# A change to a kernel

A Trainium2 kernel in raw Bass. Each change is traced through the code before it is run; then its result is given, and at the end why.

## The inputs

From the reference program:

~~~python
D_MODEL = 1024
BATCH = 1
SEQ = 512
DEPTH = 2
N_MEM = 256
EPS = 1e-6
SC_WIDTH = D_MODEL // 2
SC_GROUPS = 8
CONV_K = 3
POOL_WIDTH = D_MODEL // 2
POOL_WINDOWS = (2, 4, 8, 16)
POOL_GROUP = POOL_WIDTH // len(POOL_WINDOWS)
EVEN_IN = 3 * SC_WIDTH + POOL_WIDTH
EVEN_MIX = SC_WIDTH + POOL_WIDTH
ML_HEADS = 4
ML_HEAD_DIM = 128
ML_WIDTH = ML_HEADS * ML_HEAD_DIM
ML_CHUNK = 64
MLA_HEADS = 8
QK_NOPE = 64
QK_ROPE = 32
V_DIM = 64
Q_LORA = 384
KV_LORA = 256
MLA_WIDTH = MLA_HEADS * V_DIM
Q_BLOCK = 128
ROPE_THETA = 10000.0
ODD_SIZES = (ML_WIDTH, ML_WIDTH, ML_WIDTH, ML_WIDTH, 2 * ML_HEADS, Q_LORA, KV_LORA, QK_ROPE)
ODD_SPLIT = tuple(int(v) for v in np.cumsum(ODD_SIZES)[:-1])
ODD_IN = sum(ODD_SIZES)
ODD_MIX = ML_WIDTH + MLA_WIDTH
XA_HEADS = 4
XA_HEAD_DIM = 128
XA_WIDTH = XA_HEADS * XA_HEAD_DIM
FFN_HIDDEN = ((8 * D_MODEL + 3 * 256 - 1) // (3 * 256)) * 256
N_EVEN = (DEPTH + 1) // 2
N_ODD = DEPTH // 2
D_MIX = D_MODEL
N_DIRS = 2
DN_HEADS = 4
DN_DK = 128
def setup_inputs(seed=0):
    out = dict(first_inputs(seed))
    for name, value in second_inputs(seed + 1).items():
        if name != "x":
            out[name + "_2"] = value
    return out
def setup_inputs(seed=0):
    import zlib
    import numpy as np
    out = dict(_drawn_inputs(seed))
    spreads = {}
    factors = {'norm_xattn_g': 4.639,
     'mem_norm_g': 3.179,
     'od_q_norm_g': 8.0,
     'od_kv_norm_g': 6.548,
     'ffn1_norm_2': 3.444,
     'dn_norm_2': 19.439,
     'hy_f_freq_2': 8.0,
     'hy_norm_2': 13.217,
     'ffn2_norm_2': 5.882,
     'final_norm_2': 8.42}
    for name, (base, spread) in spreads.items():
        noise = np.random.default_rng([zlib.crc32(name.encode()), seed]).standard_normal(out[name].shape)
        drawn = base * np.exp(spread * noise) if base else spread * noise
        out[name] = __import__('jax').numpy.asarray(drawn.astype(out[name].dtype))
    for name, factor in factors.items():
        out[name] = (out[name] * factor).astype(out[name].dtype)
    return out
~~~

## The kernel

This version passes the check below. Parts that the changes do not touch are left out, as marked.

~~~python
from contextlib import ExitStack
import numpy as np
import concourse.bass as bass
from concourse import mybir
ALU = mybir.AluOpType
ACT = mybir.ActivationFunctionType
AX = mybir.AxisListType
F32 = mybir.dt.float32
F32R = mybir.dt.float32r
P = 128
S = 512
TC = S // P
# ... lines 13 to 19 left out
EVEN_ORDER = [3, 2, 1, 0]
# ... lines 21 to 39 left out
        self.nb, self.kc, self.upb, self.bpu = nb, kc, upb, bpu
        self.layer, self.step = layer, step
        self.first = first
        self.hold = hold
        self.half = half
# ... lines 45 to 51 left out
def linear(name, nblocks, kc, upb=1, bpu=1, out="fm", **kw):
# ... lines 53 to 102 left out
    for st in stages:
        st.reader = reader
        if st.kind == "norm" and st.src == "X":
            reader = st
        st.plain = plain
        st.late = st.kind == "norm" and st.src == "X"
        st.fused = st.gain == "ffn1n0"
        st.own, st.early, st.turned = st.n, 0, 0
        plain += st.kind == "latent"
        if st.kind in ("norm", "rms"):
# ... lines 113 to 125 left out
        st.opens = st.kind == "linear" and prev is not None and prev.late
# ... lines 127 to 130 left out
        elif st.kind not in ("silu_qk", "rope", "net", "prep"):
# ... lines 132 to 134 left out
        st.next_unit = u
        st.u0, st.b0, st.h0, st.nrm, st.ffn = u, b, h, norms, ffns
        st.sq0, st.su0, st.sa0 = squared, summed, added
        st.paired = st.kind in ("norm", "rms") and st.src in ("X", "HY")
        st.alone = st.late and st.own == st.n
        st.nth = seen.get(st.kind, 0)
# ... lines 141 to 163 left out
    for n, st in enumerate([st for st in stages if st.frees]):
        st.nth_free, st.frees.freed_by = n, st
    hyenas = [st for st in stages if st.kind == "norm" and st.src == "HY"]
    for n, st in enumerate(hyenas):
        st.nrm_hy = n
        joined = stages[stages.index(st) + 1]
        joined.joins = st
        st.joined_by = joined
    for st in stages:
        st.n_blocks = b
        st.last = st.kind == "linear" and st.u0 + st.nu == u
# ... lines 175 to 179 left out
def units_plain(w, kc=None):
    kc = w.shape[0] // P
# ... lines 182 to 192 left out
def pack_weights(t, stages):
    even = [c * P for c in EVEN_ORDER]
    units = []
    for st in stages:
# ... lines 197 to 350 left out
def const_columns():
# ... lines 352 to 364 left out
    half = 16
    freq = (np.float32(10000.0) ** (-np.arange(half, dtype=np.float32) / np.float32(half))).astype(np.float32)
    parts = {"ident": ident, "invcnt": invcnt.reshape(P, -1), "mask": mask, "tri": tri, "rot": rot, "freq": freq[idx % half][:, None]}
# ... lines 368 to 372 left out
def build(nc, wall, xT, memT, params, consts, pos, poolw, params2, consts2, feats, decays, mats, filters, out):
# ... lines 374 to 379 left out
    with ctx:
        top = [(nc.sbuf_base + 255) // 256 * 256]
        def place(name, shape, dt=F32, at=None):
            size = 4 * int(np.prod(shape[1:]))
            size = (size + 31) // 32 * 32
            where = top[0] if at is None else at
            if at is None:
# ... lines 387 to 397 left out
        def sem(name):
            return ctx.enter_context(nc.semaphore(name))
# ... lines 400 to 414 left out
        T = place("T", [P, 2, S])
# ... lines 416 to 488 left out
        ACC = ctx.enter_context(nc.psum_tensor("ACC", [P, 4, S], F32))
        MIX = ctx.enter_context(nc.psum_tensor("MIX", [P, 4, S], F32))
# ... lines 491 to 626 left out
        kf_sp = sem("kf_sp")
        kf_ev = sem("kf_ev")
        kf_out = [sem(f"kf_out{i}") for i in range(2)]
        kf_back = [sem(f"kf_back{i}") for i in range(2)]
        kf_k = sem("kf_k")
        hy_so = sem("hy_so")
# ... lines 633 to 638 stand in the diff
        hy_y = sem("hy_y")
        hy_z = sem("hy_z")
        ml_scale = sem("ml_scale")
        def periods(eng, st, body):
            n = -(-st.nb // (2 * st.bpu))
            lo = 1 if st.opens else 0
# ... lines 645 to 668 left out
        follows_cross = lambda st: st.norm is not None and st.norm.feeder in crossed
# ... lines 670 to 675 left out
        for st in stages:
# ... lines 677 to 685 left out
        unrolled = lambda st: st.out == "even" or st.name in ("od_rest", "kv_nope", "kv_v")
        def blocks_back(eng, p, d):
            for b in range(4):
                rows = slice(32 * b, 32 * b + 32)
                src = blocks_out.rearrange("(d b p m) r x -> d b p r m x", d=2, b=4, p=2)[d, b, p]
                eng.dma_start((XI, XIT)[d][rows, d, 8 * p:8 * p + 8, rows], src).then_inc(solved_landed[p], 16)
        def cell_columns(k, heads):
            return (LN[:, k, :] if k else LN0[:]).rearrange("p (c h) -> p c h", c=TC)[:, :, heads[0]:heads[-1] + 1]
        def head_sums(h):
            return MIX[:, 2, :] if h < 3 else ACC[:, 3 if after_cells % 2 == 0 else 0, :]
# ... lines 696 to 701 stand in the diff
        def causal_turned(kc):
            return [MIX[:, 0, :], MIX[:, 1, 0:384], MIX[:, 0, 0:256], MIX[:, 1, 384:512]][kc]
        def done_after(st, i, j):
            n, add = unit_of(st, i, (j // st.bpu + 1) * st.upb)
            return n + add
# ... lines 707 to 742 left out
        BX = put("BX", [P, 32, 32])
# ... lines 744 to 751 left out
        ZS = put("ZS", [P, 2, 4, S])
# ... lines 753 to 758 left out
        ZT = place("ZT", [P, 4, S], at=raw_at + 4 * 16 * S)
# ... lines 760 to 766 left out
        FWK = place("FWK", [P, 2, 2, 2, 256], at=raw_at + 4 * (8 + 8 + 4) * S)
# ... lines 768 to 779 left out
        def _(sp):
# ... lines 781 to 786 left out
            def load(st, i, j):
# ... lines 788 to 793 left out
                cols = unit_tiles[n] * P
                sp.dma_start(RAW[n % 2][:, 0:cols], wall[bass.ds(n + add, 1), :, 0:cols])\
                    .then_inc(w_landed[n % 2], 16)
            for st in stages:
                if st.kind == "delta":
                    L = st.layer
                    for h in range(4):
                        sp.wait_ge(dn_at, 4 * L + h + 1)
                        for b in range(4):
                            rows = slice(32 * b, 32 * b + 32)
# ... lines 804 to 825 left out
        def _(pool):
# ... lines 827 to 831 left out
            for st in stages:
# ... lines 833 to 839 left out
                if st.kind == "delta":
                    l = st.layer
                    pool.wait_ge(block_done, st.b0)
                    pool.dma_start(FWK[:].rearrange("p a b c d -> p (a b c d)"), mats[:, 0:2048]).then_inc(kf_fwd, 16)
# ... lines 844 to 866 left out
                    pool.dma_start(FWK[:].rearrange("p a b c d -> p (a b c d)"), mats[:, 0:2048]).then_inc(hy_m, 16)
# ... lines 868 to 892 left out
        def _(pe):
            def three(out_ap, wh, wl, hh, hl, first, last):
                pe.matmul(out_ap, wh, hh, start=first, stop=False)
                pe.matmul(out_ap, wh, hl, start=False, stop=False)
                return pe.matmul(out_ap, wl, hh, start=False, stop=last)
            def keep_clock(bank, n):
                for _ in range(n):
                    pe.matmul(bank[:, 0:P], ONES[:], ONES[:], start=True, stop=True)
            def pe_linear(st):
# ... lines 902 to 904 left out
                def period(i):
# ... lines 906 to 913 left out
                    for j in in_period(st, i):
# ... lines 915 to 922 left out
                        for q in range(st.upb):
# ... lines 924 to 931 left out
                            if first_unit is False and isinstance(i, int) and n + add == 1:
# ... lines 933 to 973 left out
                            else:
                                for m in range(1 if st.half and isinstance(i, int) and i * bpp + j == st.nb - 1 else 2):
                                    if second_block and m == 1 and not st.norm.fused and not follows_cross(st):
                                        sum_paired(st.norm) if st.norm.alone else late_scale(st.norm)
                                    for k in ks:
# ... lines 979 to 982 left out
                                        if m == 0 and src_h is HH and not st.whole:
                                            pe.wait_ge(h_ready, st.hin + k + 1)
                                        if m == 0 and src_h is HIDH:
# ... lines 986 to 1007 left out
                        if st.out == "even" and (i, j) == (2, 0):
                            memory_sums()
                        if st.out == "even" and (i, j) == (3, 0):
# ... lines 1011 to 1016 left out
            def joined_opening(st, norm):
                def products(j, ms, ks):
                    bank, slot = 2 * ((st.b0 + j) % 2), (st.u0 + j) % 2
                    for k in ks:
                        for m in ms:
                            c0 = (2 * k + m) * P
                            last = three(ACC[:, bank + m, :], WH[slot][:, c0:c0 + P], WL[slot][:, c0:c0 + P], HH[:, k, :], HL[:, k, :],
# ... lines 1024 to 1040 left out
            def cells_opening(st):
                cell = st.hall - 4
                def products(j, ms, ks):
                    bank, slot = 2 * ((st.b0 + j) % 2), (st.u0 + j) % 2
                    for k in ks:
                        for m in ms:
                            c0 = (2 * k + m) * P
                            last = three(ACC[:, bank + m, :], WH[slot][:, c0:c0 + P], WL[slot][:, c0:c0 + P], HH[:, k, :], HL[:, k, :],
# ... lines 1049 to 1213 left out
            def pe_delta(st):
# ... lines 1215 to 1228 left out
                def products(h):
                    if h:
                        pe.wait_ge(dn_at, 4 * L + h)
                    for c in range(TC):
                        cs = slice(c * P, c * P + P)
                        mm = pe.matmul(ACC[:, 2 + c // 2, 256 * (c % 2):256 * (c % 2) + 256], DQ[:, 4 + h, cs],
                                       DQ[:, h:h + 5:4, cs], start=True, stop=True)
# ... lines 1236 to 1245 left out
                def joined(d, lev):
                    w = (32, 64)[lev]
                    return [(slice(o + w * d, o + w * d + w), slice(o + w - w * d, o + 2 * w - w * d)) for o in ((0, 64), (0,))[lev]]
                def columns(c, rows):
                    return slice(c * P + rows.start, c * P + rows.stop)
# ... lines 1251 to 1322 left out
                def output(p, s):
# ... lines 1324 to 1326 left out
                    if s:
                        for d in range(2):
                            for a in range(2):
                                h, b, cs = 2 * p + a, 2 * d + a, slice(at[d] * P, at[d] * P + P)
                                qe = E1[:, h, cs] if d == 0 else DQ[:, h, cs]
                                pe.matmul(MIX[:, 2 + a, cs], ST[:, (s - 1) % 2, b, :], qe, start=False, stop=False, skip_group_check=True)
                    pe.wait_ge(dn_ub, 8 * L + 4 * p + s + 1)
                    for d in range(2):
                        for a in range(2):
                            h, b, cs = 2 * p + a, 2 * d + a, slice(at[d] * P, at[d] * P + P)
                            mm = pe.matmul(MIX[:, 2 + a, cs], UB[:, b, :], AT[:, h, d, at[d], :], start=(s == 0 and d == 0),
# ... lines 1338 to 1340 left out
                def filters_made(o, q):
                    p, kc = q // 2, q % 2
                    bank = (ACC[:, 0:2], MIX[:, 2:4], MIX[:, 0:2], ACC[:, 2:4])[q]
# ... lines 1344 to 1352 left out
                    first = 1 + p + 2 * P * kc
                    for k in range(2):
                        mm = pe.matmul(bank[:, k, :], HD[:, first:first + 2 * P - 1:2], WF[:, o, k, :], start=True, stop=True)
                    mm.then_inc(kf_f, 1)
                def filter_spectrum(o, fc):
                    bank = (ACC, MIX)[fc]
# ... lines 1359 to 1362 left out
                    for cs in range(2):
                        for p in range(2):
                            for kc in range(2):
                                q = 2 * p + kc
                                src = FS0[:, cs, q, :] if o == 0 else FS1[:, q, :] if cs == 0 else (FS1A, FS1B)[q // 2][:, q % 2, :]
                                mm = pe.matmul(bank[:, 2 * cs + p, :], FWK[:, cs, p, kc, fc * P:fc * P + P], src,
# ... lines 1369 to 1451 left out
                def signal_turned(half):
                    for q in (2 * half, 2 * half + 1):
                        p, kc = q // 2, q % 2
                        for m in range(4):
                            first = p + 2 * P * kc
                            mm = pe.transpose(ACC[:, q, m * P:m * P + P], HY[:, m, first:first + 2 * P - 1:2], ident)
                    mm.then_inc(hy_zt, 1)
                def signal_spectrum(fc, p, css):
                    bank = (ACC, MIX)[fc]
                    for cs in css:
                        for kc in range(2):
                            mm = pe.matmul(bank[:, 2 * cs + p, :], FWK[:, cs, p, kc, fc * P:fc * P + P], ZT[:, 2 * p + kc, :],
# ... lines 1464 to 1481 left out
                pe.wait_ge(hy_ztc, 4 * L + 2)
                pe.wait_ge(hy_m, 16 * (L + 1))
                signal_spectrum(0, 1, (0, 1)).then_inc(hy_so, 1)
                pe.wait_ge(dn_oc, 4 * L + 4)
                head_scales(1, MIX[:, 0:2])
                signal_spectrum(0, 0, (0, 1)).then_inc(hy_sp, 1)
                signal_spectrum(1, 1, (1,))
                pe.wait_ge(t_ready, st.h0 + 4)
                signal_spectrum(1, 1, (0,)).then_inc(hy_so, 1)
                signal_spectrum(1, 0, (0, 1)).then_inc(hy_sp, 1)
# ... lines 1492 to 1501 left out
            def pe_hyena(st):
                L = st.layer
                def next_spectrum(n):
                    for m in range(4):
                        pe.wait_ge(hy_z, 8 * L + m + 1)
                        for q in (2, 3, 0, 1):
                            first = q // 2 + 2 * P * (q % 2)
# ... lines 1509 to 1527 stand in the diff
                            for p in range(2):
                                for cs in range(2):
                                    mm = pe.matmul(ACC[:, m, 256 * p:256 * p + 256], ZS[:, fc, 2 * p + cs, m * P:m * P + P],
                                                   INV[:, cs, p, fc, :], start=(fc == cs == p == 0), stop=(fc == 1 and cs == 1),
                                                   skip_group_check=True)
# ... lines 1533 to 1538 left out
            def pe_mla(st):
# ... lines 1540 to 1571 left out
                def output(h):
# ... lines 1573 to 1575 left out
                    rows = slice(64 * (h % 2), 64 * (h % 2) + 64)
# ... lines 1577 to 1645 left out
            for st in stages:
                {"linear": pe_linear, "norm": pe_norm, "rms": pe_norm, "mem": lambda st: None, "latent": lambda st: None,
                 "even": pe_even, "xattn": pe_xattn, "rope": lambda st: None, "mla": pe_mla, "mlstm": pe_mlstm,
                 "net": pe_net, "prep": pe_prep, "silu_qk": lambda st: None, "delta": pe_delta, "hyena": pe_hyena}[st.kind](st)
        @block.scalar
        def _(act):
            step = Steps(act, act_step)
            def split_hi(n, add, i, st=None):
# ... lines 1654 to 1658 left out
                cols = unit_columns(n, add, st)
                act.activation(WH[n % 2][:, 0:cols], RAW[n % 2][:, 0:cols], ACT.Copy).then_inc(w_hi, 1)
            def act_linear(st):
                def period(i):
                    for j in in_period(st, i):
                        b = i * (2 * st.bpu) + (st.b0 + j)
                        pair = (st.b0 + j) % 2
                        for q in range(st.upb):
                            if st.bpu == 1 or j % st.bpu == 0:
# ... lines 1668 to 1671 left out
                                if st.half and isinstance(i, int) and i == j == 0:
# ... lines 1673 to 1709 left out
                        if st.out == "nope":
                            act.wait_ge(unit_done, done_after(st, i, j))
                            dst = DEST[st.dest][0:64, 4 * j:4 * j + 4, :].rearrange("p (m e) n -> p m e n", e=2)
                            act.activation(dst[:, :, 1, :], ACC[64:128, 2 * pair:2 * pair + 2, :], ACT.Copy).then_inc(nope_copied, 1)
# ... lines 1714 to 1716 left out
                        if st.out in ("conv5", "conv3"):
                            act.wait_ge(block_done, b + 1)
                            for m in range(2):
                                ch = i * 4 + (2 * (st.first + j) + m)
                                dst = DEST[st.dest][:, bass.ds(ch, 1), :].rearrange("p a n -> p (a n)")
                                if st.out == "conv5":
                                    a = act.activation(dst, CVT[:, j, m, :], ACT.Copy,
# ... lines 1724 to 1729 left out
                        if st.out == "even" and j == 0:
# ... lines 1731 to 1733 left out
                            act.activation(EV_GC[:], ACC[:, 2 * pair, :], ACT.Copy).then_inc(ev_gc, 1)
# ... lines 1735 to 1739 left out
            def hi_chunks(h0, dests, width=S, first=0):
                for c, d in list(enumerate(dests))[first:]:
                    act.wait_ge(t_ready, h0 + c + 1)
                    act.activation(HH[:, d, 0:width], T[:, (h0 + c) % 2, 0:width], ACT.Copy).then_inc(h_hi, 1)
            def late_hi(st, first, end):
# ... lines 1745 to 1751 left out
                for c in range(first, end):
# ... lines 1753 to 1756 left out
                    if st.b0 == 0 and c == 2:
                        act.wait_ge(w_landed[0], 16)
                        act.activation(WH[0][:, 8 * P:], RAW[0][:, 8 * P:], ACT.Copy).then_inc(w_hi, 1)
                    act.activation(HH[:, slot_of(st, c), :], X[:, c, :], ACT.Copy, scale=gain_of(st, c)).then_inc(h_hi, 1)
# ... lines 1761 to 1772 left out
            def act_squares(st, first=None, end=None):
# ... lines 1774 to 1779 left out
                if st.paired:
                    for k in range((st.n - st.own) // 2 if first is None else first, st.n // 2 if end is None else end):
# ... lines 1782 to 1813 left out
            def act_even(st):
                act.wait_ge(unit_done, st.u0)
                for c in range(4):
                    act.wait_ge(block_done, st.b0 - 6 + 2 * c)
                    act.activation(HH[:, c, :], EV_YA[:, c, :], ACT.Copy).then_inc(h_hi, 1)
                hi_chunks(st.h0, range(8), first=4)
# ... lines 1820 to 1841 left out
            def copy_turned(st, h):
# ... lines 1843 to 1846 left out
                act.activation(XPT[:, h % 2, :, :], MIX[:, 0:2, :], ACT.Copy).then_inc(xs_copied, 1)
            def act_mem(st):
                act.wait_ge(mem_dve, 3)
                for c in range(KD):
                    act.wait_ge(slot_free, 7 * st.freed_by.nth_free + c // 2 + 1)
                    act.activation(mem_part(HH, c), MEM[:, c, :], ACT.Copy, scale=par(st.gain, c)).then_inc(h_hi, 1)
# ... lines 1853 to 1866 left out
            def act_latent(st):
                act.wait_ge(unit_done, st.next_unit)
                act.wait_ge(norm_done, st.plain + 1)
                for c in range(5):
                    act.activation(HH[:, c, :], OZ[:, c, :], ACT.Copy).then_inc(h_hi, 1)
            def memory_squares():
                act.wait_ge(side_landed, MEM_IN)
                for half in range(2):
                    a = act.activation(MSQ[:, 4 * half:4 * half + 4, :], MEM[:, 4 * half:4 * half + 4, :], ACT.Square)
# ... lines 1876 to 1914 left out
            def act_delta(st):
# ... lines 1916 to 1927 left out
                def copy_tokens(h):
# ... lines 1929 to 1931 left out
                    act.activation(DQ[:, 4 + h:9 + h:4, :], MIX[:, 0:2, :], ACT.Copy).then_inc(dn_kv, 1)
                def grown_keys(p, a):
# ... lines 1934 to 1938 left out
                    for d in range(2):
                        for c in range(TC):
                            k = act.activation(KG[:, a, d, c, :], DQ[:, 4 + h, c * P:c * P + P], ACT.Copy, scale=EG[:, d, c, h:h + 1])
                    k.then_inc(dn_kgd, 1)
                def copy_left(p, a, lev):
                    act.wait_ge(dn_y, 8 * L + 4 * p + 2 * lev + a + 1)
                    act.activation(YS[:, a].rearrange("p d c n -> p d (c n)"), ACC[:, 2 * a:2 * a + 2, :], ACT.Copy).then_inc(dn_yc, 1)
                def copy_keys(p, a):
                    act.wait_ge(dn_uw, 4 * L + 2 * p + a + 1)
                    act.activation(WT[:, 2 * p + a].rearrange("p d c n -> p d (c n)"), ACC[:, 2 * a:2 * a + 2, :], ACT.Copy,
                                   scale=-1.0).then_inc(dn_wt, 1)
                def copy_values(p, s):
# ... lines 1951 to 1955 left out
                    act.activation(SQ[:, 0, :], MIX[:, 0, :], ACT.Copy).then_inc(dn_ub, 1)
                def copy_out(p):
                    act.wait_ge(dn_o, 2 * L + p + 1)
                    for a in range(2):
                        act.activation(DQ[:, 8 + 2 * p + a, :], MIX[:, 2 + a, :], ACT.Copy).then_inc(dn_oc, 1)
                def keep_spectrum(o, fc):
                    act.wait_ge(kf_sp, 4 * L + 2 * o + fc + 1)
                    for i in range(2):
                        if o or fc:
                            act.wait_ge(kf_out[i], 64 * L + 16 * (2 * o + fc))
                        act.activation((SQ, T)[i][:], (ACC, MIX)[fc][:, 2 * i:2 * i + 2, :], ACT.Copy).then_inc(kf_ev, 1)
# ... lines 1967 to 2002 left out
                def head_hi(h):
                    act.wait_ge(t_ready, st.h0 + h + 1)
                    act.activation(HH[:, h, :], DQ[:, 8 + h, :], ACT.Copy).then_inc(h_hi, 1)
                def copy_signal(half):
                    act.wait_ge(hy_zt, 4 * L + 2 - half)
                    act.activation(ZT[:, 2 * half:2 * half + 2, :], ACC[:, 2 * half:2 * half + 2, :], ACT.Copy).then_inc(hy_ztc, 1)
# ... lines 2009 to 2034 left out
            def act_hyena(st):
                L = st.layer
                for o in range(2):
                    n = 2 * L + o
                    if o:
                        for half in (1, 0):
# ... lines 2041 to 2052 stand in the diff
                if st.step == 0:
                    return
                act.wait_ge(angle_ready, 2)
                act.activation(SIN[:], ANG[:, 2, :], ACT.Sin)
                act.activation(COS[:], ANG[:, 3, :], ACT.Sin).then_inc(rope_act, 1)
            def key_roped():
                act.wait_ge(rope_done, 1)
                act.activation(KM[64:96, :, :], SQ[0:32, 0, :].unsqueeze(1).to_broadcast([32, 8, S]), ACT.Copy).then_inc(rope_act, 1)
            def query_roped(m):
                act.wait_ge(rope_done, m + 2)
                for j in range(4):
                    a = act.activation(QM[64:96, 4 * m + j, :], QR[32 * j:32 * j + 32, m, :], ACT.Copy)
                a.then_inc(rope_act, 1)
            def act_mla(st):
                act.wait_ge(ml_columns, 1)
                act.activation(LA[:].rearrange("p a b -> p (a b)"), MIX[:, 3, 0:16], ACT.Copy)
# ... lines 2069 to 2090 left out
            def copy_causal(h, part):
# ... lines 2092 to 2095 left out
                act.activation(MPT[:, at:at + (512, 512, 256)[part]], MIX[:, (0, 1, 0)[part], 0:(512, 512, 256)[part]], ACT.Copy)\
                    .then_inc(ma_copied, 1)
            def act_mlstm(st):
# ... lines 2099 to 2120 left out
                hi_chunks(st.h0, range(4), first=2)
# ... lines 2122 to 2127 left out
            act.activation(PRE[:], ONES[:, 0:1], ACT.Copy)
            act.wait_ge(half_landed, 16)
            act.activation(WH[0][:, 0:8 * P], RAW[0][:, 0:8 * P], ACT.Copy).then_inc(half_hi, 1)
            for st in stages:
                {"linear": act_linear, "norm": act_norm, "rms": act_rms, "mem": act_mem, "latent": act_latent,
                 "even": act_even, "xattn": act_xattn, "rope": act_rope, "mla": act_mla, "mlstm": act_mlstm,
                 "net": act_net, "prep": act_prep, "silu_qk": act_silu_qk, "delta": act_delta, "hyena": act_hyena}[st.kind](st)
        @block.vector
        def _(v):
            step = Steps(v, dve_step)
            fin = Steps(v, fin_step)
            def split_lo(n, add, i, st=None):
                v.wait_ge(w_hi, n + add + 1)
                cols = unit_columns(n, add, st)
                v.tensor_tensor(WL[n % 2][:, 0:cols], RAW[n % 2][:, 0:cols], WH[n % 2][:, 0:cols], ALU.subtract).then_inc(w_lo, 1)
            def dve_linear(st):
                per = {"ffn": 2, "even": 7, "conv5": 14, "conv3": 6}.get(st.out, 0)
# ... lines 2145 to 2157 left out
                def period(i):
                    if not (st.opens and isinstance(i, int) and i == 0) and not unrolled(st):
                        step.n = i * per + n0
                    for j in in_period(st, i):
                        b = i * (2 * st.bpu) + (st.b0 + j)
                        pair = (st.b0 + j) % 2
                        for q in range(st.upb):
                            if st.bpu == 1 or j % st.bpu == 0:
# ... lines 2166 to 2168 left out
                                if st.half and isinstance(i, int) and i == j == 0:
# ... lines 2170 to 2200 left out
                        off = i * (2 * st.bpu) + (j + (st.first if st.out == "fm" else 0))
                        if st.out in ("conv5", "conv3"):
                            taps = (0, 1, 3, 4) if st.out == "conv5" else (0, 2)
                            mid = 2 if st.out == "conv5" else 1
                            cv = i * 2 + (12 * st.layer + (6 if st.out == "conv3" else 0) + st.first + j + 1)
# ... lines 2206 to 2210 left out
                            for k in taps:
                                for m in range(2):
                                    ch = i * 4 + (2 * (st.first + j) + m)
                                    sh = k - mid
                                    to = slice(max(0, -sh), S - max(0, sh))
                                    fr = slice(max(0, sh), S - max(0, -sh))
# ... lines 2217 to 2224 left out
                        elif st.out == "fm" and st.half and isinstance(off, int) and off == st.nb - 1:
# ... lines 2226 to 2265 left out
                        elif st.out == "ffn":
# ... lines 2267 to 2276 left out
                            v.tensor_tensor(HIDL[:, bass.ds(off, 1), :], T[:, j:j + 1, :], HIDH[:, bass.ds(off, 1), :],
                                            ALU.subtract).then_inc(hid_ready, 1)
# ... lines 2279 to 2281 left out
                        elif st.out == "even" and j == 0:
# ... lines 2283 to 2296 left out
                        elif st.out == "even":
# ... lines 2298 to 2312 left out
            def chunks(h0, n, produce, dests, width=S):
                for c in range(n + 1):
# ... lines 2315 to 2318 left out
                    if c:
                        v.wait_ge(h_hi, h0 + c)
                        v.tensor_tensor(HL[:, dests[c - 1], 0:width], T[:, (h0 + c - 1) % 2, 0:width],
                                        HH[:, dests[c - 1], 0:width], ALU.subtract).then_inc(h_ready, 1)
# ... lines 2323 to 2359 left out
            def late_chunks(st, first, end):
                for c in range(first, end):
                    if st.b0 == 0 and c == 2:
                        v.wait_ge(w_hi, 1)
                        v.tensor_tensor(WL[0][:, 8 * P:], RAW[0][:, 8 * P:], WH[0][:, 8 * P:], ALU.subtract).then_inc(w_lo, 1)
# ... lines 2365 to 2367 left out
                    v.scalar_tensor_tensor(HL[:, slot_of(st, c), :], X[:, c, :], gain_of(st, c), HH[:, slot_of(st, c), :], ALU.mult, ALU.subtract)\
                        .then_inc(h_ready, 1)
            def scaled_squares(first, end):
                for c in range(first, end):
# ... lines 2372 to 2415 left out
            def pooled_values(at):
# ... lines 2417 to 2427 left out
                v.tensor_tensor(EV_PD[:, at, 0:16], EV_PD[:, at, 0:16], EV_XB[:, at, 0:16], ALU.subtract).then_inc(pooled, 1)
# ... lines 2429 to 2463 left out
            def dve_latent(st):
                for c in range(5):
                    v.wait_ge(h_hi, st.h0 + c + 1)
                    v.tensor_tensor(HL[:, c, :], OZ[:, c, :], HH[:, c, :], ALU.subtract).then_inc(h_ready, 1)
# ... lines 2468 to 2473 left out
            def dve_even(st):
                v.wait_ge(block_done, st.b0)
                def lo(c):
                    v.wait_ge(h_hi, st.h0 + c + 1)
                    src = EV_YA[:, c, :] if c < 4 else T[:, (st.h0 + c) % 2, :]
                    v.tensor_tensor(HL[:, c, :], src, HH[:, c, :], ALU.subtract).then_inc(h_ready, 1)
# ... lines 2480 to 2496 left out
            def dve_xattn(st):
# ... lines 2498 to 2515 left out
                def lo(c):
                    v.wait_ge(h_hi, st.h0 + c + 1)
                    v.tensor_tensor(HL[:, c, :], T[:, (st.h0 + c) % 2, :], HH[:, c, :], ALU.subtract).then_inc(h_ready, 1)
# ... lines 2519 to 2533 left out
            def dve_rope(st):
# ... lines 2535 to 2538 left out
                for dst, quarter in [((2, 0.0), (3, 0.25))[st.step]]:
                    step(v.tensor_scalar(ANG[:, 1, :], ANG[:, 0, :], TURN, quarter, ALU.mult, ALU.add))
                    step(v.tensor_scalar(ANG[:, 1, :], ANG[:, 1, :], ROUND, None, ALU.add))
                    step(v.tensor_scalar(ANG[:, 1, :], ANG[:, 1, :], ROUND, None, ALU.subtract))
# ... lines 2543 to 2560 left out
            def dve_mla(st):
# ... lines 2562 to 2579 left out
                def pair_lo(c):
                    v.wait_ge(h_hi, st.h0 + c + 1)
                    v.tensor_tensor(HL[:, 4 + c, :], T[:, (st.h0 + c) % 2, :], HH[:, 4 + c, :], ALU.subtract).then_inc(h_ready, 1)
# ... lines 2583 to 2594 left out
            def dve_mlstm(st):
                v4 = lambda ap: ap.rearrange("p (a b) -> p a b", a=TC)
                v.wait_ge(ml_acts, 3)
                def statistics(part, heads):
                    v.wait_ge(ml_ssq, heads[-1] + 1)
                    cols = lambda k: cell_columns(k, heads)
# ... lines 2601 to 2603 left out
                    step(v.tensor_copy(cols(1), den))
                    step(v.scalar_tensor_tensor(cols(1), cols(1), -1.0, cols(1), ALU.mult, ALU.max))
                    step(v.tensor_tensor(cols(1), cols(1), cols(0), ALU.max))
                    step(v.reciprocal(cols(4), cols(1)))
                    step(v.tensor_tensor(cols(5), cols(4), cols(4), ALU.mult))
                    step(v.tensor_tensor(cols(5), cols(5), ssq, ALU.mult))
                    v.tensor_scalar(cols(2), cols(5), 1.0 / P, EPS, ALU.mult, ALU.add).then_inc(ml_var, 1)
                    v.wait_ge(ml_root, part + 1)
                    newton(cols(6), cols(2), cols(3), cols(7), cols(5))
                    step(v.tensor_tensor(cols(6), cols(6), cols(4), ALU.mult))
# ... lines 2614 to 2647 left out
            def out_head(st, h):
# ... lines 2649 to 2653 left out
                v.tensor_tensor(HL[:, h, :], T[:, (st.h0 + h) % 2, :], HH[:, h, :], ALU.subtract).then_inc(h_ready, 1)
            def dve_prep(st):
# ... lines 2656 to 2682 left out
                if st.step == 5:
# ... lines 2684 to 2692 left out
                    step(v.tensor_tensor(GT[:, 1], GT[:, 2], GT[:, 0], ALU.subtract))
                    for d in range(2):
                        a = v.tensor_tensor(GT[:, 8, d], GT[:, 0, d], dch(GL[:, 6])[:, d], ALU.subtract)
                    a.then_inc(dn_gc, 1)
            def dve_delta(st):
# ... lines 2698 to 2704 left out
                def differences(h):
                    sums = ACC[:, 0:2, :] if h % 2 == 0 else MIX[:, 2:4, :]
                    v.wait_ge(dn_gb, 4 * L + h + 1)
                    step(v.tensor_tensor(DT[:, h], both(sums), over(GB, h), ALU.subtract))
# ... lines 2709 to 2714 left out
                def decayed_filters(o, q):
                    bank = (ACC[:, 0:2], MIX[:, 2:4], MIX[:, 0:2], ACC[:, 2:4])[q]
                    v.wait_ge(kf_f, 8 * L + 4 * o + q + 1)
                    if o == 0:
                        v.tensor_tensor(FS0[:, :, q, :], bank, DEC[:, q:q + 1, :].to_broadcast([P, 2, S]), ALU.mult).then_inc(kf_fd, 1)
                    else:
                        v.tensor_tensor(FS1[:, q, :], bank[:, 0, :], DEC[:, q, :], ALU.mult)
                        v.tensor_tensor((FS1A, FS1B)[q // 2][:, q % 2, :], bank[:, 1, :], DEC[:, q, :], ALU.mult).then_inc(kf_fd, 1)
                def solve_blocks():
# ... lines 2724 to 2726 left out
                    for j in range(31):
# ... lines 2728 to 2731 left out
                        done = v.tensor_tensor(BX[:, j + 1:32, 0:n], BX[:, j + 1:32, 0:n], tmp, ALU.subtract)
                        if j < 30:
                            step(done)
                    done.then_inc(blocks_solved, 1)
                def turn_blocks(p):
                    v.wait_ge(solved_landed[p], 128 * (L + 1))
                    v.wait_ge(kf_sp, 4 * L + 4)
                    for h in (2 * p, 2 * p + 1):
                        m = slice(TC * h, TC * h + TC)
                        v.transpose(XIT[:, 0, m].rearrange("p c n -> p (c n)"), XI[:, 0, m].rearrange("p c n -> p (c n)"))
                        v.transpose(XI[:, 1, m].rearrange("p c n -> p (c n)"), XIT[:, 1, m].rearrange("p c n -> p (c n)")).then_inc(dn_xt, 1)
                def corner(tile, a, h, d, rows, cols):
                    return v.tensor_scalar(tile[rows, d, TC * h:TC * h + TC, cols],
                                           ACC[rows, 2 * a + d, :].rearrange("p (c n) -> p c n", c=TC)[:, :, cols], -1.0, None, ALU.mult)
                def keep_right(p, a):
                    v.wait_ge(dn_t, 12 * L + 6 * p + a + 1)
                    h = 2 * p + a
                    for o in (0, 64):
                        corner(XI, a, h, 0, slice(o + 32, o + 64), slice(o, o + 32))
                        k = corner(XI, a, h, 1, slice(o, o + 32), slice(o + 32, o + 64))
                    k.then_inc(dn_tc, 1)
                def keep_turned(p, a):
                    v.wait_ge(dn_t, 12 * L + 6 * p + 2 + a + 1)
                    h = 2 * p + a
                    for o in (0, 64):
                        corner(XIT, a, h, 0, slice(o, o + 32), slice(o + 32, o + 64))
                        k = corner(XIT, a, h, 1, slice(o + 32, o + 64), slice(o, o + 32))
                    k.then_inc(dn_tc, 1)
                def keep_last(p, a):
                    v.wait_ge(dn_t, 12 * L + 6 * p + 4 + a + 1)
                    h = 2 * p + a
                    corner(XIT, a, h, 0, slice(0, 64), slice(64, 128))
                    corner(XIT, a, h, 1, slice(64, 128), slice(0, 64)).then_inc(dn_tc, 1)
# ... lines 2765 to 2819 left out
                def norm_sums(p, sums):
                    w = slice(8 * p, 8 * p + 8)
# ... lines 2822 to 2824 left out
                def norm_scale(p):
                    w = slice(8 * p, 8 * p + 8)
# ... lines 2827 to 2838 left out
                def low(h):
                    v.wait_ge(h_hi, st.h0 + h + 1)
                    v.tensor_tensor(HL[:, h, :], DQ[:, 8 + h, :], HH[:, h, :], ALU.subtract).then_inc(h_ready, 1)
# ... lines 2842 to 2868 left out
            def filter_differences(o, fc):
                return v.tensor_tensor(KS[:, fc, 1:4:2, :], KR[o][:, fc, 0:4:2, :], KR[o][:, fc, 1:4:2, :], ALU.subtract)
            def dve_net(st):
# ... lines 2872 to 2877 left out
                step(v.tensor_scalar(a, MIX[0:64, 1, :], PAR2[0:64, p0 + i:p0 + i + 1], PAR2[0:64, p0 + 3:p0 + 4], ALU.add, ALU.mult))
                step(v.tensor_scalar(b, a, TURN, ROUND, ALU.mult, ALU.add))
                step(v.tensor_scalar(b, b, ROUND, None, ALU.subtract))
                step(v.scalar_tensor_tensor(a, b, -PI2[0], a, ALU.mult, ALU.add))
                step(v.scalar_tensor_tensor(a, b, -PI2[1], a, ALU.mult, ALU.add))
                step(v.scalar_tensor_tensor(a, b, -PI2[2], a, ALU.mult, ALU.add))
# ... lines 2884 to 2900 stand in the diff
                        step(v.tensor_tensor(y[:, 0:2], pt[:, 0:2], pt[:, 2:4], ALU.subtract))
                        step(v.tensor_tensor(swapped(PT2[:]), swapped(ZS[:, fc]), swapped(KS[:, fc])[:, ::-1], ALU.mult))
                        step(v.tensor_tensor(y[:, 2:4], pt[:, 0:2], pt[:, 2:4], ALU.add))
                        v.tensor_tensor(z[:, 0:2], y[:, 0:4:2], y[:, 1:4:2], ALU.add)
                        v.tensor_tensor(z[:, 2:4], y[:, 0:4:2], y[:, 1:4:2], ALU.subtract).then_inc(hy_a, 1)
                for o in range(2):
                    n = 2 * L + o
                    if o:
                        v.wait_ge(kf_back[1], 16 * (L + 1))
                        for fc in range(2):
                            filter_sums(1, fc)
                            last = filter_differences(1, fc)
# ... lines 2913 to 2920 stand in the diff
                        v.wait_ge(hy_y, 4 * n + at + 1)
                        y = ACC[:, m, :].rearrange("p (two t) -> p t two", two=2)
                        z = HY[:, m, :].rearrange("p (t two) -> p t two", two=2)
                        step(v.scalar_tensor_tensor(z, z, par(f"skip{L}", 4 * o + m), y, ALU.mult, ALU.add))
                        v.tensor_tensor(HY[:, m, :], HY[:, m, :], HY[:, 4 + 4 * o + m, :], ALU.mult).then_inc(hy_z, 1)
                split_lo(st.next_unit + 1, 0, 0)
# ... lines 2927 to 2937 left out
            v.tensor_tensor(WL[0][:, 0:8 * P], RAW[0][:, 0:8 * P], WH[0][:, 0:8 * P], ALU.subtract).then_inc(half_lo, 1)
            for st in stages:
                {"linear": dve_linear, "norm": dve_norm, "rms": dve_rms, "mem": lambda st: None, "latent": dve_latent,
                 "even": dve_even, "xattn": dve_xattn, "rope": dve_rope, "mla": dve_mla, "mlstm": dve_mlstm,
# ... lines 2942 to 2969 left out
~~~

## The check

Each version is built for the chip and then run in the instruction-level simulator with its race detector on. The run must end, and the outputs must be finite and agree with the reference within bounds. A version can fail by a data race, a semaphore race, a deadlock, NaN or inf, wrong values, a read of memory that it has not written, or a refusal by the build. The simulator fills memory that was never written with NaN and refuses most reads of bytes that still belong to an earlier tile.

## Change 1, to the kernel above

~~~diff
--- before.py
+++ after.py
@@ -633,6 +633,8 @@
         hy_sp = sem("hy_sp")
         hy_odd = sem("hy_odd")
         hy_spd = sem("hy_spd")
+        hy_half = sem("hy_half")
+        hy_halfodd = sem("hy_halfodd")
         hy_zt = sem("hy_zt")
         hy_ztc = sem("hy_ztc")
         hy_a = sem("hy_a")
@@ -696,6 +698,9 @@
         def bank_order(st, n):
             turned = n % 2 and hyena_out[st.layer].b0 % 2
             return (2, 3, 0, 1) if turned else (0, 1, 2, 3)
+        def half_columns(st, n, half):
+            first = P * bank_order(st, n)[2 * half]
+            return slice(first, first + 2 * P)
         def causal_scores(h):
             one, two = 2 * (h % 2), 2 * (h % 2) + 1
             return [ACC[:, two, 384:512], MIX[:, 2, 0:256], ACC[:, two, 0:384], ACC[:, one, :]]
@@ -1509,19 +1514,28 @@
                             mm = pe.transpose(MIX[:, q, m * P:m * P + P], HY[:, m, first:first + 2 * P - 1:2], ident)
                             if m == 3 and q % 2:
                                 mm.then_inc(hy_zt, 1)
-                    for fc, bank in ((0, ACC), (1, MIX)):
+                    for half in range(2):
+                        cols = half_columns(st, n, half)
                         for p in (1, 0):
-                            pe.wait_ge(hy_ztc, 4 * L + 4 if fc else 4 * L + 4 - p)
+                            pe.wait_ge(hy_ztc, 4 * L + 4 - p)
                             for cs in range(2):
                                 for kc in range(2):
-                                    mm = pe.matmul(bank[:, 2 * cs + p, :], FWK[:, cs, p, kc, fc * P:fc * P + P],
-                                                   ZT[:, 2 * p + kc, :], start=(kc == 0), stop=(kc == 1))
-                            mm.then_inc((hy_sp, hy_so)[p], 1)
+                                    mm = pe.matmul(ACC[:, 2 * half + p, 256 * cs:256 * cs + 256], FWK[:, cs, p, kc, 0:P],
+                                                   ZT[:, 2 * p + kc, cols], start=(kc == 0), stop=(kc == 1))
+                            mm.then_inc((hy_sp, hy_so)[p] if half else hy_half, 1)
+                    for p in (1, 0):
+                        for cs in range(2):
+                            for kc in range(2):
+                                mm = pe.matmul(MIX[:, 2 * cs + p, :], FWK[:, cs, p, kc, P:2 * P],
+                                               ZT[:, 2 * p + kc, :], start=(kc == 0), stop=(kc == 1))
+                        mm.then_inc((hy_sp, hy_so)[p], 1)
                 def inverse(n):
                     for fc in range(2):
                         if fc:
                             pe.wait_ge(hy_spd, 2 * n + fc + 1)
                             keep_clock(MIX[:, 0, :], 8)
+                        if n % 2 and fc == 0:
+                            pe.wait_ge(hy_spd, 2 * n + 1)
                         for at, m in enumerate(bank_order(st, n)):
                             if at % 2 == 0:
                                 pe.wait_ge(hy_a, 4 * n + 2 * fc + at // 2 + 1)
@@ -2041,12 +2055,21 @@
                             act.wait_ge(hy_zt, 4 * L + 4 - half)
                             act.activation(ZT[:, 2 * half:2 * half + 2, :], MIX[:, 2 * half:2 * half + 2, :], ACT.Copy).then_inc(hy_ztc, 1)
                     for fc, bank in ((0, ACC), (1, MIX)):
-                        act.wait_ge(hy_so, 2 * n + fc + 1)
-                        if 2 * n + fc:
-                            act.wait_ge(hy_spd, 2 * n + fc)
-                        for cs in range(2):
-                            odd = act.activation(T[:, cs, :], bank[:, 2 * cs + 1, :], ACT.Copy)
-                        odd.then_inc(hy_odd, 1)
+                        halves = o == 1 and fc == 0
+                        for half in range(2 if halves else 1):
+                            if halves and half == 0:
+                                act.wait_ge(hy_half, 2 * L + 1)
+                            else:
+                                act.wait_ge(hy_so, 2 * n + fc + 1)
+                            if 2 * n + fc and half == 0:
+                                act.wait_ge(hy_spd, 2 * n + fc)
+                            if halves:
+                                odd = act.activation(T[:, :, half_columns(st, n, half)],
+                                                     ACC[:, 2 * half + 1, :].rearrange("p (c n) -> p c n", c=2), ACT.Copy)
+                            else:
+                                for cs in range(2):
+                                    odd = act.activation(T[:, cs, :], bank[:, 2 * cs + 1, :], ACT.Copy)
+                            odd.then_inc(hy_halfodd if halves and half == 0 else hy_odd, 1)
                 split_hi(st.next_unit, 0, 0)
                 split_hi(st.next_unit + 1, 0, 0)
             def act_rope(st):
@@ -2884,17 +2907,27 @@
                 v.tensor_scalar(a, a, PI_IN, -PI_IN, ALU.min, ALU.max).then_inc(hy_arg, 1)
             def dve_hyena(st):
                 L = st.layer
-                def combine(n, fc):
-                    bank = (ACC, MIX)[fc]
-                    v.wait_ge(hy_odd, 2 * n + fc + 1)
-                    v.wait_ge(hy_sp, 2 * n + fc + 1)
-                    v.tensor_tensor(ZS[:, fc, 0:4:2, :], bank[:, 0:4:2, :], T[:], ALU.add)
-                    v.tensor_tensor(ZS[:, fc, 1:4:2, :], bank[:, 0:4:2, :], T[:], ALU.subtract).then_inc(hy_spd, 1)
-                    v.wait_ge(hy_spd, 2 * n + fc + 1)
-                def multiply(n, fc):
-                    for half in range(2):
-                        first = P * bank_order(st, n)[2 * half]
-                        cols = slice(first, first + 2 * P)
+                def combine(n, fc, half=None):
+                    if half is None:
+                        cols, even = slice(0, S), (ACC, MIX)[fc][:, 0:4:2, :]
+                    else:
+                        cols, even = half_columns(st, n, half), ACC[:, 2 * half, :].rearrange("p (c n) -> p c n", c=2)
+                    if half == 0:
+                        v.wait_ge(hy_halfodd, L + 1)
+                        v.wait_ge(hy_half, 2 * L + 2)
+                    else:
+                        v.wait_ge(hy_odd, 2 * n + fc + 1)
+                        v.wait_ge(hy_sp, 2 * n + fc + 1)
+                    v.tensor_tensor(ZS[:, fc, 0:4:2, cols], even, T[:, :, cols], ALU.add)
+                    done = v.tensor_tensor(ZS[:, fc, 1:4:2, cols], even, T[:, :, cols], ALU.subtract)
+                    if half == 0:
+                        step(done)
+                    else:
+                        done.then_inc(hy_spd, 1)
+                        v.wait_ge(hy_spd, 2 * n + fc + 1)
+                def multiply(n, fc, halves=(0, 1)):
+                    for half in halves:
+                        cols = half_columns(st, n, half)
                         swapped = lambda t: t.rearrange("p (a b) n -> p a b n", a=2)[:, :, :, cols]
                         z, k, pt, y = ZS[:, fc, :, cols], KS[:, fc, :, cols], PT2[:, :, cols], YT[:, :, cols]
                         step(v.tensor_tensor(pt, z, k, ALU.mult))
@@ -2913,8 +2946,13 @@
                         last.then_inc(kf_k, 1)
                         v.wait_ge(kf_k, n + 1)
                     for fc in range(2):
-                        combine(n, fc)
-                        multiply(n, fc)
+                        if o == 1 and fc == 0:
+                            for half in range(2):
+                                combine(n, fc, half)
+                                multiply(n, fc, (half,))
+                        else:
+                            combine(n, fc)
+                            multiply(n, fc)
                     if o:
                         split_lo(st.next_unit, 0, 0)
                     for at, m in enumerate(bank_order(st, n)):
~~~

### Trace

1. Hunks in order.
- Semaphores `hy_half` and `hy_halfodd` are added.
- `half_columns(st, n, half)` gives a 256-wide slice starting at `P * bank_order(st, n)[2 * half]`.
- `next_spectrum`: the fc=0 products go to ACC in a per-half layout, bank `2 * half + p`, column block `256 * cs`. The fc=1 products keep their MIX layout but lose their own `hy_ztc` wait.
- `inverse`: PE gains a wait on `hy_spd` for odd n at fc=0.
- `act_hyena`: for o=1, fc=0 the odd copies into T are made in two halves.
- `dve_hyena`: `combine` takes a half, `multiply` takes a list of halves, and the o=1, fc=0 loop alternates them.

2. Column slices. Not turned, half 0 gives 0:256 and half 1 gives 256:512. Turned, `(2, 3, 0, 1)` gives 256:512 and then 0:256. Either way the two halves cover all 512 columns once. The old `multiply` computed the same slices.

3. PE, fc=0, L=0. The order is half 0 p=1 to ACC bank 1, p=0 to bank 0, then half 1 p=1 to bank 3, p=0 to bank 2. Does `start=(kc == 0)` for cs=1 damage cs=0 in the same bank? The Trainium skill's PSUM page says that first_mm clears bits over the whole bank but not data. The order is cs=0 kc=0, cs=0 kc=1 (stop), then cs=1 kc=0. The first group is finished when its bits are cleared, so its 256 columns keep their sums. Each output is 256 fp32, 1 KiB, inside one bank. FWK `0:P` is the old `fc * P` slice for fc=0, and `ZT[:, 2 * p + kc, cols]` is 256 wide, matching the output.

4. May ACC be overwritten at this point? DVE read ACC as `y` in the n=2L output step, and each `hy_z` increment follows that read. PE waits for `hy_z` at 8L+1 to 8L+4 before the transposes, so all four banks are released.

5. ZT readiness. ACT copies half 1 first (wait `hy_zt` 4L+3), then half 0 (4L+4). PE waits for `hy_ztc` >= 4L+3 at p=1, which covers ZT[2:4], and 4L+4 at p=0, which covers ZT[0:2]. The removed fc=1 wait was 4L+4, protecting MIX while ACT still read it. The p=0 wait of half 0 stands earlier on the same PE queue with that value, so the MIX products remain ordered after both copies.

6. Semaphore counts, L=0, n=1. `hy_half` becomes 1 after bank 1 and 2 after bank 0. The half 1 products raise `hy_so` to 3 and `hy_sp` to 3, and the MIX products raise both to 4. ACT half 0 waits for `hy_half` 1, half 1 for `hy_so` 3, fc=1 for `hy_so` 4. For L=1 (n=3) the same formulas give `hy_half` 3 and 4, `hy_so` 7 and 8. Every one of these increments is PE's, and PE matmuls complete in program order, so no wait can be met by another increment.

7. ACT copies. Output `T[:, :, half_columns(...)]` is [P, 2, 256]. Input bank `2 * half + 1` split as (c n) is [P, 2, 256] with c = cs, the layout that PE wrote. The operands are fp32, PSUM to SBUF, legal for ScalarE. T was last read by combine(2L, 1), and half 0 waits for `hy_spd` 2n, i.e. 2 for n=1, which is that combine's increment. Half 1 has no such wait but follows half 0 on ACT's queue and writes other columns. `hy_halfodd` gets one increment per layer and `hy_odd` still two per n.

8. DVE combine half 0, n=1. It waits for `hy_halfodd` 1 and `hy_half` 2. `even` is ACC bank 0, [P, 2, 256]; `ZS[:, fc, 0:4:2, cols]` and `T[:, :, cols]` have the same shape. There is one PSUM input and one SBUF input, which VectorE allows. Rows 0 and 2 receive even + odd for cs 0 and 1, rows 1 and 3 the difference, as before. Afterwards `step(done)` takes the place of the `hy_spd` wait. The Steps body is left out, but the printed code uses `step` between dependent operations in the same way.

9. Could the missing `hy_spd` increment on half 0 shift a count? Half 1 does `done.then_inc(hy_spd, 1)` and waits for 2n+1 = 3. Combine fc=1 then gives 4. Total is two per n, so every reader keeps its value. ACT's fc=1 write of T waits for 3, after both halves have read T, since DVE half 0 was stepped before.

10. Bank conflicts during the overlap. While ACT reads bank 1, PE writes 0, 3, 2. While DVE reads bank 0, PE writes 3 and 2. ACT reads bank 3 only after `hy_so` 3, with PE on bank 2. DVE reads bank 2 after `hy_sp` 3, with PE on MIX. No two engines share a bank.

11. The sharpest question is the inverse. `hy_a` 4n+1 now arrives after multiply half 0, before ACT and DVE have read banks 3 and 2. When turned, `inverse` writes m=2 first, which is still live. The new line `pe.wait_ge(hy_spd, 2 * n + 1)` precedes the m loop. That value comes from combine half 1, which itself followed `hy_odd` (ACT's reads of banks 1 and 3). All ACC readers are thus finished. For even n both combines still precede `hy_a`.

12. Can that wait hang? Combine half 1 needs `hy_sp` and `hy_odd`, which need only PE's spectrum products, all issued earlier on PE. ACT half 0 needs `hy_spd` 2n, from the previous n. No cycle forms. DVE stands in multiply half 0 without needing PE.

13. ZS hazards. PE's inverse(2L) read ZS[fc=0]; DVE waited for `hy_y` through 4(2L)+4 before o=1, so those reads are over. Combine half 1 writes the columns that PE does not yet read, and the new wait orders PE after it in any case. PT2 and YT are used by DVE alone in separate columns per half. KS is complete for both fc through the `kf_k` wait before the loop.

14. `hy_a` count: multiply with `(0,)` then `(1,)` gives 4n+1, 4n+2; fc=1 gives 4n+3, 4n+4. PE waits for `4 * n + 2 * fc + at // 2 + 1`, unchanged.

15. The argument of `next_spectrum` is newly used by `half_columns(st, n, half)`; the old body never read it. Its call is left out. With 2L+1 all engines agree; with another parity and an odd `b0` the halves would be exchanged. Printed lines do not decide this. The total of semaphores is also unseen, and two more are a small growth.

16. Weighing: every printed wait, count, shape and bank closes. The riskiest new access is the inverse write into ACC banks 2 and 3 while half 1 may be unread, closed by `pe.wait_ge(hy_spd, 2 * n + 1)`. The remaining doubt is the unseen call argument, which would show as wrong values. The forecast is that the version passes.

Verdict before the run: it passes the check (chance of passing: 86 in 100).

### Result

The version passed the check.

## Why change 1 passed

A near version failed with a data race:

~~~text
PsumBankConflict: PSUM bank conflict (core 0): Activation READ(ACC) and the earlier PE WRITE(ACC) both use PSUM bank 1, partitions 0-31, and nothing orders them: the earlier instruction is PE instruction #8982 and engine Activation is only synchronized with PE instructions through #8976.
Prior Instruction I-8883 :  PE Matmult out=[dt.float32@ACC_set+512:[[2048, 128], [1, 256]]] in=[dt.float32@ZT_138_set+1536:[[2048, 128], [1, 256]], dt.float32@FWK_145_set+768:[[2048, 128], [1, 128]]] start_tensor_calc=False stop_tensor_calc=True tile_size=(128, 128) tile_position=(0, 0) 
[cut]
~~~

From that version to this one (the hunks that bear on the fault; one other is left out):

~~~diff
--- before.py
+++ after.py
@@ -1521,5 +1521,5 @@
                             for cs in range(2):
                                 for kc in range(2):
-                                    mm = pe.matmul(ACC[:, 2 * cs + p, cols], FWK[:, cs, p, kc, 0:P],
+                                    mm = pe.matmul(ACC[:, 2 * half + p, 256 * cs:256 * cs + 256], FWK[:, cs, p, kc, 0:P],
                                                    ZT[:, 2 * p + kc, cols], start=(kc == 0), stop=(kc == 1))
                             mm.then_inc((hy_sp, hy_so)[p] if half else hy_half, 1)
@@ -2064,7 +2064,10 @@
                             if 2 * n + fc and half == 0:
                                 act.wait_ge(hy_spd, 2 * n + fc)
-                            cols = half_columns(st, n, half) if halves else slice(0, S)
-                            for cs in range(2):
-                                odd = act.activation(T[:, cs, cols], bank[:, 2 * cs + 1, cols], ACT.Copy)
+                            if halves:
+                                odd = act.activation(T[:, :, half_columns(st, n, half)],
+                                                     ACC[:, 2 * half + 1, :].rearrange("p (c n) -> p c n", c=2), ACT.Copy)
+                            else:
+                                for cs in range(2):
+                                    odd = act.activation(T[:, cs, :], bank[:, 2 * cs + 1, :], ACT.Copy)
                             odd.then_inc(hy_halfodd if halves and half == 0 else hy_odd, 1)
                 split_hi(st.next_unit, 0, 0)
@@ -2905,7 +2908,10 @@
             def dve_hyena(st):
                 L = st.layer
-                def combine(n, fc, cols=slice(0, S), first=False):
-                    bank = (ACC, MIX)[fc]
-                    if first:
+                def combine(n, fc, half=None):
+                    if half is None:
+                        cols, even = slice(0, S), (ACC, MIX)[fc][:, 0:4:2, :]
+                    else:
+                        cols, even = half_columns(st, n, half), ACC[:, 2 * half, :].rearrange("p (c n) -> p c n", c=2)
+                    if half == 0:
                         v.wait_ge(hy_halfodd, L + 1)
                         v.wait_ge(hy_half, 2 * L + 2)
@@ -2913,7 +2919,7 @@
                         v.wait_ge(hy_odd, 2 * n + fc + 1)
                         v.wait_ge(hy_sp, 2 * n + fc + 1)
-                    v.tensor_tensor(ZS[:, fc, 0:4:2, cols], bank[:, 0:4:2, cols], T[:, :, cols], ALU.add)
-                    done = v.tensor_tensor(ZS[:, fc, 1:4:2, cols], bank[:, 0:4:2, cols], T[:, :, cols], ALU.subtract)
-                    if first:
+                    v.tensor_tensor(ZS[:, fc, 0:4:2, cols], even, T[:, :, cols], ALU.add)
+                    done = v.tensor_tensor(ZS[:, fc, 1:4:2, cols], even, T[:, :, cols], ALU.subtract)
+                    if half == 0:
                         step(done)
                     else:
~~~

The easiest place to break is PE writing half 1 of the fc=0 spectrum while ACT still reads half 0. In the near version `ACC[:, 2 * cs + p, cols]` put p=1 of both halves into banks 1 and 3. Of PE's spectrum products, ACT's half 0 copy waits only for those up to the first `hy_half` increment, and PE goes on without a wait for that copy.

The message names an ACT read and PE #8982 on bank 1, with ACT synchronized only through #8976. The printed write is `ACC_set+512`, 256 wide, from `ZT_138_set+1536` and `FWK_145_set+768`: cs=0, p=1, kc=1, columns 0:256. It is likely half 1: #8976 closes half 0 p=1, four p=0 products follow, and #8982 is the second product of half 1.

Disjoint columns do not help. The message and the Trainium skill's PSUM page both go by bank and 32-partition quadrant. Now `ACC[:, 2 * half + p, 256 * cs:256 * cs + 256]` gives half 0 banks 0 and 1 and half 1 banks 2 and 3. ACT and DVE read `ACC[:, 2 * half + 1, :]` and `ACC[:, 2 * half, :]` to match. The later inverse writes are held by `pe.wait_ge(hy_spd, 2 * n + 1)`, which follows the last combine reads of ACC.

On a chip. No chip run of this version is shown, and a pass in the simulator leaves that open.

The trace in hindsight. Step 10 decided it: it lists the bank of each engine through the overlap, the very conflict the near version had. Step 11 rightly closes the inverse writes.

One aside in step 11 is false: "For even n both combines still precede `hy_a`". For even n, `combine(n, 0)` is one full-width call before `hy_a` 4n+1, while `combine(n, 1)` comes after 4n+2. The ACC conclusion stands, since the fc=1 combine reads MIX.

Steps 8 and 9 relied on the body of Steps, which is left out, and step 15 on the left-out call of `next_spectrum`. The pass settles both for the checker. The near message also bears on the call: if #8982 is half 1 with columns 0:256, the order was turned, so n was odd.

To carry over. When a PSUM producer is split so that a reader starts on its first part, list the banks per part rather than the columns, and check that later parts and the next writer stay off each bank still being read or wait for its readers.
